# A change to a kernel

A Trainium2 kernel in Tile. Each change is traced through the code before it is run; then its result is given, and at the end why.

## The inputs

From the reference program:

~~~python
D_MODEL = 1024
BATCH = 1
SEQ = 2048
DEPTH = 2
DEC_BATCH = 8
DEC_SEQ = 8
PAST_LEN = 16384
PAGE_SIZE = 128
N_MIXERS = 2
N_LAYERS_A = (DEPTH + N_MIXERS - 1) // N_MIXERS
N_LAYERS_B = DEPTH // N_MIXERS
A_HEADS = 8
A_DK = 128
A_DV = 128
A_QK = A_HEADS * A_DK
A_VW = A_HEADS * A_DV
A_CONV_CH = 2 * A_QK + A_VW
CONV_W = 4
A_PROJ = A_CONV_CH + A_VW + 2 * A_HEADS
B_HEADS = 4
B_DK = 256
B_DV = 512
B_QK = B_HEADS * B_DK
B_VW = B_HEADS * B_DV
B_PROJ = 2 * B_QK + 2 * B_VW
CHUNK = 64
ROPE_BASE = 10000.0
EPS = 1e-6
F32 = jnp.float32
kernel_name = 'hybrid_gdn_retention_step'
_drawn_inputs = setup_inputs
def setup_inputs(seed: int = 0) -> dict:
    key = jax.random.key(seed)
    ks = jax.random.split(key, 16)
    nrm = jax.random.normal
    dt = jnp.exp(jax.random.uniform(ks[8], (N_LAYERS_A, A_HEADS), F32,
                                    math.log(1e-3), math.log(1e-1)))
    return {
        'x_prompt': nrm(ks[0], (BATCH, SEQ, D_MODEL), F32),
        'x_sample': nrm(ks[1], (DEC_BATCH, DEC_SEQ, D_MODEL), F32),
        'state_gdn_ssm': 0.1 * nrm(ks[2], (N_LAYERS_A, DEC_BATCH, A_HEADS, A_DK, A_DV), F32),
        'state_gdn_conv': nrm(ks[3], (N_LAYERS_A, DEC_BATCH, CONV_W - 1, A_CONV_CH), F32),
        'state_ret': 0.1 * nrm(ks[4], (N_LAYERS_B, DEC_BATCH, B_HEADS, B_DK, B_DV), F32),
        'norm_w': 1.0 + 0.02 * nrm(ks[5], (DEPTH, D_MODEL), F32),
        'w_in_a': nrm(ks[6], (N_LAYERS_A, D_MODEL, A_PROJ), F32) * D_MODEL ** -0.5,
        'conv_w_a': nrm(ks[7], (N_LAYERS_A, CONV_W, A_CONV_CH), F32) * CONV_W ** -0.5,
        'a_log_a': jnp.log(jax.random.uniform(ks[9], (N_LAYERS_A, A_HEADS), F32, 1.0, 16.0)),
        'dt_bias_a': dt + jnp.log(-jnp.expm1(-dt)),
        'onorm_a': 1.0 + 0.02 * nrm(ks[10], (N_LAYERS_A, A_DV), F32),
        'w_out_a': nrm(ks[11], (N_LAYERS_A, A_VW, D_MODEL), F32) * A_VW ** -0.5,
        'w_in_b': nrm(ks[12], (N_LAYERS_B, D_MODEL, B_PROJ), F32) * D_MODEL ** -0.5,
        'onorm_b': 1.0 + 0.02 * nrm(ks[13], (N_LAYERS_B, B_HEADS, B_DV), F32),
        'w_out_b': nrm(ks[14], (N_LAYERS_B, B_VW, D_MODEL), F32) * B_VW ** -0.5,
        'final_norm_w': 1.0 + 0.02 * nrm(ks[15], (D_MODEL,), F32),
    }
def setup_inputs(seed=0):
    import zlib
    import numpy as np
    out = dict(_drawn_inputs(seed))
    spreads = {}
    factors = {'onorm_a': 3.314, 'onorm_b': 6.04, 'final_norm_w': 2.848}
    for name, (base, spread) in spreads.items():
        noise = np.random.default_rng([zlib.crc32(name.encode()), seed]).standard_normal(out[name].shape)
        drawn = base * np.exp(spread * noise) if base else spread * noise
        out[name] = __import__('jax').numpy.asarray(drawn.astype(out[name].dtype))
    for name, factor in factors.items():
        out[name] = (out[name] * factor).astype(out[name].dtype)
    return out
~~~

## The kernel

This version passes the check below. Parts that the changes do not touch are left out, as marked.

~~~python
import math
from contextlib import ExitStack
import numpy as np
import concourse.bass as bass
import concourse.tile as tile
from concourse import mybir
from concourse._compat import with_exitstack
F32 = mybir.dt.float32
F32R = mybir.dt.float32r
AF = mybir.ActivationFunctionType
ALU = mybir.AluOpType
SEQ = 2048
D = 1024
NS = 64
AH = 8
BH = 4
EPS = 1e-6
TB = 512
PAST = 16384.0
_OUTS = lambda S: [
    ("yT", (D, S + NS)),
    ("ssm_p", (AH, 128, 128)),
# ... lines 23 to 28 left out
class _Pipe:
    def __init__(self):
        self.t = 0.0
        self.tasks = []
    def add(self, gen, prio, deps=(), lat=0.0):
        k = _Task(gen, prio, [d for d in deps if d is not None and not d.done], self.t + lat)
        self.tasks.append(k)
        return k
    def _runnable(self):
        return [k for k in self.tasks if all(d.done for d in k.deps)]
    def _step(self, k):
        try:
            k.ready = self.t + next(k.gen)
        except StopIteration:
            k.done = True
            self.tasks.remove(k)
    def pump(self):
        while True:
            c = [k for k in self._runnable() if k.ready <= self.t]
            if not c:
                return
            self._step(min(c, key=lambda k: (k.prio, k.ready)))
    def wait(self, *ks):
        for k in ks:
            while k is not None and not k.done:
                self.pump()
                if not k.done:
                    self.t = max(self.t, min(x.ready for x in self._runnable()))
    def drain(self):
        while self.tasks:
            self.wait(self.tasks[0])
class _Task:
    def __init__(self, gen, prio, deps, ready):
        self.gen, self.prio, self.deps, self.ready, self.done = gen, prio, deps, ready, False
@with_exitstack
def tile_hybrid(ctx: ExitStack, tc: tile.TileContext, a: dict, S: int):
    nc = tc.nc
    V, ACT, PL = nc.vector, nc.scalar, nc.gpsimd
    NB = S // TB
    SBO = 2
    XC = TB + NS
    pipe = _Pipe()
    def mm(out, lhsT, rhs, start=True, stop=True):
        ins = nc.tensor.matmul(out, lhsT, rhs, start=start, stop=stop)
        n = rhs.free_size()
        pipe.t += (max(0.4167 * n, 107.0) if rhs.dtype == F32R else max(1.667 * n, 110.0)) / 1000.0
        if PIN:
            tc.keep_in_program_order(ins)
    def tr(out, x):
        p = x.shape[0]
        ins = nc.tensor.transpose(out, x, ident[:p, :p])
        pipe.t += 0.11
        if PIN:
            tc.keep_in_program_order(ins)
    cst = ctx.enter_context(tc.tile_pool(name="cst", bufs=1))
    sb = ctx.enter_context(tc.tile_pool(name="sb", bufs=1))
    dr = ctx.enter_context(tc.tile_pool(name="dr", bufs=1, space=bass.MemoryType.DRAM))
    ab = ctx.enter_context(tc.tile_pool(name="ab", bufs=1))
    ps = ctx.enter_context(tc.tile_pool(name="ps", bufs=1, space=bass.MemoryType.PSUM))
    def pp(name):
        return ps.tile([128, 512], F32, tag="pp", bufs=3, name=name)
    def pf(name):
        return ps.tile([128, 512], F32, tag="f", bufs=2, name=name)
    def pc(name):
        return ps.tile([128, 512], F32, tag="c", bufs=2, name=name)
    def po(name):
        return ps.tile([128, 512], F32, tag="o", bufs=1, name=name)
    def until(task):
        while task is not None and not task.done:
            yield 0.3
    v3 = lambda t, b: t.rearrange("p (a b) -> p a b", b=b)
    blk = lambda t: t.rearrange("p (g s) -> p g s", s=32)[:, :, 0:8]
    oct_ = lambda t: t.rearrange("p (g s) -> p g s", s=8)
    x1p_d = dr.tile([D, S + NS], F32, name="x1p_d")
    x1_d = dr.tile([D, S + NS], F32, name="x1_d")
    def const(name, shape, src, pool=cst):
        t = pool.tile(list(shape), F32, name=name)
        nc.sync.dma_start(t, src)
        return t
    ident = const("ident", (128, 128), a["masks"][:, 0, :])
    ones = const("ones", (128, 128), a["masks"][:, 1, :])
    nw = const("nw", (128, 2, 8), a["norm_w"])
    fnw = const("fnw", (128, 8), a["fnw"])
    mhalf = cst.tile([128, 8], F32, name="mhalf")
    phalf = cst.tile([128, 8], F32, name="phalf")
    PL.memset(mhalf, -0.5)
    PL.memset(phalf, 0.5)
    ssB = cst.tile([128, NB, 4], F32, name="ssB")
    ssBs = cst.tile([64, 1], F32, name="ssBs")
    def wload(src):
        raw = sb.tile([128, 1024], F32, tag="wraw", bufs=2, name="wraw")
        nc.sync.dma_start(raw, src)
        w = sb.tile([128, 2, 1024], F32R, tag="w", bufs=2, name="w")
        ACT.copy(w[:, 0, :], raw)
        V.tensor_tensor(w[:, 1, :], raw, w[:, 0, :].bitcast(F32), op=ALU.subtract)
        return w
    def split(hi, lo, x):
        ACT.copy(hi, x)
        V.tensor_tensor(lo, x, hi.bitcast(F32), op=ALU.subtract)
    PASSES = ((0, 0), (0, 1), (1, 0))
    def proj(wk, xk, nk, width, name="pp"):
        ss = [(0, width)] if width <= 512 else [(0, width // 2), (width // 2, width)]
        pst = [pp(name) for _ in ss]
        for k in range(nk):
            for i, (wl, xl) in enumerate(PASSES):
                for (s, e), p in zip(ss, pst):
                    mm(p[:, : e - s], wk(k, wl), xk(k, xl)[:, s:e],
                       start=(k == 0 and i == 0), stop=(k == nk - 1 and i == 2))
            if k < nk - 1:
                pipe.pump()
        return [(p, s, e) for (s, e), p in zip(ss, pst)]
    def colproj2(srcs, xk, width):
        ws = [wload(c) for c in srcs]
        h = width // 2
        if width <= 512:
            pst = [[(pp("pp2"), 0, width)] for _ in srcs]
        else:
            pst = [[(pp("pp2"), 0, h), (pp("pp2"), h, width)], [(pp("pp2"), 0, h), (pc("pp2"), h, width)]]
        for k in range(8):
            for w, out in zip(ws, pst):
                for i, (wl, xl) in enumerate(PASSES):
                    for p, s, e in out:
                        mm(p[:, : e - s], w[:, wl, k * 128 : (k + 1) * 128], xk(k, xl)[:, s:e],
                           start=(k == 0 and i == 0), stop=(k == 7 and i == 2))
            if k < 7:
                pipe.pump()
        return pst
    def colproj(src, xk, width):
        w = wload(src)
        return proj(lambda k, wl: w[:, wl, k * 128 : (k + 1) * 128], xk, 8, width)
    def pieces(pst, lo, hi):
        out = []
        for p, s, e in pst:
            l, h = max(s, lo), min(e, hi)
            if l < h:
                out.append((p[:, l - s : h - s], l - lo, h - lo))
        return out
    def rstd_of(ms, out, rows, n):
        V.tensor_scalar(ms, ms, 1.0 / D, EPS, op0=ALU.mult, op1=ALU.add)
        PL.tensor_tensor(out, ms, mhalf[:rows, :n], op=ALU.pow)
    def bcast_rstd(r, rs, name):
        rb = sb.tile([128, XC], F32, tag="rb", name=name)
        p = pp("rbp")
        for c in range(4):
            dg = sb.tile([128, 128], F32, tag="dg", bufs=2, name="dg")
            V.tensor_scalar(dg, ident, r[:, c : c + 1], None, op0=ALU.mult)
            mm(p[:, c * 128 : (c + 1) * 128], ones, dg)
        ACT.copy(rb[:, :TB], p)
        if rs is not None:
            p = pp("rbs")
            dg = sb.tile([128, 128], F32, tag="dg", bufs=2, name="dgs")
            V.tensor_scalar(dg[:64, :64], ident[:64, :64], rs, None, op0=ALU.mult)
            mm(p[:, :NS], ones[:64, :], dg[:64, :64])
            ACT.copy(rb[:, TB:], p[:, :NS])
        return rb
    def build_xn(src, n, layer, rb, width):
        xn = []
        for k in range(8):
            xs = sb.tile([128, XC], F32, tag="xst", bufs=3, name="xs")
            nc.sync.dma_start(xs[:, :TB], src[k * 128 : (k + 1) * 128, n * TB : (n + 1) * TB])
            if width > TB:
                nc.sync.dma_start(xs[:, TB:], src[k * 128 : (k + 1) * 128, S : S + NS])
            t = sb.tile([128, XC], F32, tag="tmp", bufs=2, name="xt")
            V.scalar_tensor_tensor(t[:, :width], xs[:, :width], nw[:, layer, k : k + 1], rb[:, :width],
                                   op0=ALU.mult, op1=ALU.mult)
            x = sb.tile([128, 2, XC], F32R, tag=f"xn{k}", name=f"xn{k}")
            split(x[:, 0, :width], x[:, 1, :width], t[:, :width])
            xn.append(x)
        return xn
    sa = ExitStack()
    pa = sa.enter_context(tc.tile_pool(name="pa", bufs=1))
    dA = ctx.enter_context(tc.tile_pool(name="dA", bufs=2, space=bass.MemoryType.DRAM))
# ... lines 201 to 205 left out
    slot = const("slot", (128, 5), a["slot"], pa)
# ... lines 207 to 213 left out
    tail = pa.tile([128, 24, 3], F32, name="tail")
    PL.memset(tail, 0.0)
    CS = pa.tile([128, 24, NS], F32, name="CS")
    ZS = pa.tile([128, AH, NS], F32, name="ZS")
    OGS = pa.tile([128, AH, NS], F32, name="OGS")
    Sst = []
    for g in range(4):
        s = pa.tile([128, 2, 128], F32, name=f"Sst{g}")
        PL.memset(s, 0.0)
        Sst.append(s)
    stA = [None, None]
    def stats_A(n, samp, cs):
        if cs[0] == 0:
            stA[0] = sb.tile([128, 8], F32, tag="ss", bufs=2, name="ss")
            stA[1] = sb.tile([128, 8], F32, tag="rr", bufs=2, name="rr")
        ss, rr = stA
        for c in cs:
            xt = sb.tile([128, 1024], F32, tag="wraw", bufs=2, name="xnat")
            r0 = n * TB + c * 128
            nc.sync.dma_start(xt, a["x_nat"][r0 : r0 + 128, :])
            ACT.activation(xt, xt, AF.Square, accum_out=ss[:, c : c + 1])
        if cs[-1] == 3:
            rstd_of(ss[:, 0:4], rr[:, 0:4], 128, 4)
            if samp:
                xt = sb.tile([128, 1024], F32, tag="wraw", bufs=2, name="xnat")
                nc.sync.dma_start(xt[:64], a["x_nat"][S : S + NS, :])
                ACT.activation(xt[:64], xt[:64], AF.Square, accum_out=ss[:64, 4:5])
                rstd_of(ss[:64, 4:5], rr[:64, 4:5], 64, 1)
    def gates(ba, nq, samp, out):
        N8 = nq * 8
        def sm(name, keep=False):
            tag = ("s_" if samp and keep else "g_") + name
            return pa.tile([128, 4, 8], F32, tag=tag, bufs=1 if samp or not keep else 2, name=name)[:, :nq, :]
        fl = lambda t: t.rearrange("p q h -> p (q h)")
        bc = lambda t: t.unsqueeze(1).to_broadcast([128, nq, 8])
        yield 3.0
        gp = v3(pf("gp"), 128)
        for q in range(nq):
            tr(gp[:, q, :40], ba[:40, q * 128 : (q + 1) * 128])
        gt = pa.tile([128, 4, 40], F32, tag="gt", name="gt")[:, :nq, :]
        V.tensor_copy(gt, gp[:, :nq, :40])
        bb, aa = gt[:, :, 0:8], gt[:, :, 32:40]
        beta, xa, ax, e, u = sm("beta", True), sm("xa"), sm("ax"), sm("e"), sm("u")
        lu, nd, g = sm("lu"), sm("nd"), sm("g")
        V.tensor_tensor(xa, aa, bc(dtb), op=ALU.add)
# ... lines 259 to 266 left out
        V.scalar_tensor_tensor(lu, xa, 0.0, lu, op0=ALU.max, op1=ALU.add)
# ... lines 268 to 276 left out
        mm(gs[:, 1, :N8], onesS if samp else ones, fl(g))
        G, ks, eGl = sm("G", True), sm("ks", True), None
        V.tensor_copy(fl(G), gs[:, 0, :N8])
        V.tensor_tensor(fl(ks), gs[:, 1, :N8], fl(G), op=ALU.subtract)
        ACT.activation(ks, ks, AF.Exp)
        if not samp:
            eGl = sm("eGl", True)
            ACT.activation(fl(eGl), gs[:, 1, :N8], AF.Exp)
        yield 1.5
        gtp = pf("gtp")
        tr(gtp[:N8, :128], fl(G))
        gr = pa.tile([32, 128], F32, tag="gr", name="gr")
        V.tensor_copy(gr[:N8], gtp[:N8, :128])
        Gd = dA.tile([4, 8, 128], F32, tag="Gds" if samp else "Gd", name="Gd")
# ... lines 291 to 294 left out
    def norms(sq):
        npz = pf("npz")
        for u in range(8):
            mm(npz[:, u : u + 1], sq[:, u, :], ones[:, 0:1])
        n2 = pa.tile([128, 8], F32, tag="n2", bufs=2, name="n2")
        V.tensor_scalar(n2, npz[:, 0:8], EPS, None, op0=ALU.add)
        return n2
    def front_k(x, gt, nq, hsl, samp):
        nh = hsl.stop - hsl.start
        QK = x.QK
        u8 = lambda t: v3(t, nh)
        Gb = ab.tile([128, 8, 128], F32, tag="gd", bufs=2, name="Gb")
        for q in range(nq):
            nc.sync.dma_start(Gb[:, q * nh : (q + 1) * nh, :], gt["Gd"][q, hsl].partition_broadcast(128))
        dec = ab.tile([128, 8, 128], F32, tag="gd", bufs=2, name="dec")
# ... lines 310 to 312 left out
        rc = pa.tile([128, 8], F32, tag="rc", bufs=2, name="rc")
        V.reciprocal(rc, n2)
        Bv = pa.tile([128, 8], F32, tag="Bv", bufs=2, name="Bv")
        V.tensor_tensor(u8(Bv), gt["beta"][:, :, hsl], u8(rc), op=ALU.mult)
        nk = pa.tile([128, 8], F32, tag="nk", bufs=2, name="nk")
        PL.tensor_tensor(nk, n2, phalf, op=ALU.pow)
        kds = pa.tile([128, 8], F32, tag="kds", bufs=2, name="kds")
        V.tensor_tensor(u8(kds), gt["ks"][:, :, hsl], u8(Bv), op=ALU.mult)
        X = ab.tile([128, 8, 128], F32, tag="X", bufs=2, name="X")
# ... lines 322 to 336 left out
        if samp:
            x.el = pa.tile([128, 8, 4], F32, tag="el", name="el")
            V.tensor_copy(x.el.unsqueeze(3), Gb.rearrange("p u (g s) -> p u g s", s=32)[:, :, :, 7:8])
        x.X, x.dec, x.Gb, x.nk, x.kds = X, dec, Gb, nk, kds
    def front_x(x, samp):
        X = x.X
        sl = dA.tile([4, 8, 32, 32], F32, tag="sl", name="sl")
# ... lines 344 to 346 left out
        LP = ab.tile([128, 32, 32], F32, tag="LP", name="LP")
        VP = pa.tile([128, 32, 8], F32, tag="VP", name="VP")
# ... lines 349 to 352 left out
        for m in range(nst):
            n = nst - m
            ncol = m // 4 + 1
            tm = pa.tile([128, 256], F32, tag="tm", name="tm")
# ... lines 357 to 361 left out
        XP = pa.tile([128, 8, 32], F32, tag="XP", name="XP")
        ACT.copy(XP, VP.rearrange("p r c -> p c r"))
        sx = dA.tile([32, 8, 4, 32], F32, tag="sx", name="sx")
# ... lines 365 to 370 left out
        if samp:
            yield LAT_SUBS
            return
        VD = pa.tile([128, 8, 64], F32, tag="VD", name="VD")
        PL.memset(VD[0:32, :, 32:64], 0.0)
# ... lines 376 to 378 left out
        Pb = pa.tile([128, 8, 64], F32, tag="Pb", name="Pb")
# ... lines 380 to 407 left out
    def front_q(x):
        QK, dec, Gb, kds = x.QK, x.dec, x.Gb, x.kds
        Am = pa.tile([128, 8, 128], F32, tag="Am", name="Am")
        Kd = pa.tile([128, 8, 128], F32, tag="Kd", name="Kd")
# ... lines 412 to 414 left out
        eq = pa.tile([128, 8], F32, tag="eq", bufs=2, name="eq")
# ... lines 416 to 430 left out
    def front_v(x, VTq):
        vn = pa.tile([128, 8, 128], F32, tag="vn", name="vn")
        for q in range(2):
# ... lines 434 to 438 left out
            for u in range(4):
                tr(tp[:, u, :], VTu(u))
            V.tensor_tensor(vn[:, q4], tp, x.nk[:, q4].unsqueeze(2).to_broadcast([128, 4, 128]), op=ALU.mult)
            yield 1.0
        x.vn = vn
    posts = [None, None]
    def post(gen):
        posts.append(pipe.add(gen, 1, [posts[-1]]))
    def gdn_on(o, u0, x):
        ss = pa.tile([128, 2], F32, tag="oss", bufs=2, name="oss")
        on = pa.tile([128, 2, 128], F32, tag="on", bufs=2, name="on")
        for j in range(2):
            ACT.activation(on[:, j, :], o[:, j, :], AF.Square, scale=128.0 ** -0.5, accum_out=ss[:, j : j + 1])
        so = pa.tile([128, 2], F32, tag="so", bufs=2, name="so")
        PL.tensor_tensor(so, ss, x.eq[:, u0 : u0 + 2], op=ALU.add)
        PL.tensor_tensor(so, so, mhalf[:, :2], op=ALU.pow)
        V.tensor_tensor(on, o, so.unsqueeze(2).to_broadcast([128, 2, 128]), op=ALU.mult)
        return on
    def gdn_post(on, fin):
        yield LAT_O
        oT = v3(pc("oT"), 128)
        for j in range(2):
            tr(oT[:, j, :], on[:, j, :])
        fin(oT)
    def chain(n, g, x, Z, gt, OG):
        eGl = gt["eGl"]
        hsl = slice(2 * g, 2 * g + 2)
        S_ = Sst[g]
        QK, X, Am, Kd, vn = x.QK, x.X, x.Am, x.Kd, x.vn
        for c in range(4):
            u0 = 2 * c
            ks = v3(pc("ks")[:, :256], 128)
            for hh in range(2):
                mm(ks[:, hh, :], QK[:, u0 + hh, 0, :], S_[:, hh, :])
            cy = pa.tile([128, 2, 128], F32, tag="cy", name="cy")
            V.tensor_tensor(cy, vn[:, u0 : u0 + 2, :], ks, op=ALU.subtract)
            yield LAT_C
            yp = v3(pc("yp")[:, :256], 128)
            for hh in range(2):
                mm(yp[:, hh, :], X[:, u0 + hh, :], cy[:, hh, :])
            o = v3(po("o")[:, :256], 128)
            for hh in range(2):
                mm(o[:, hh, :], QK[:, u0 + hh, 1, :], S_[:, hh, :], start=(hh == 0), stop=False)
            V.tensor_tensor(S_, S_, eGl[:, c, hsl].unsqueeze(2).to_broadcast([128, 2, 128]), op=ALU.mult)
            y = pa.tile([128, 2, 128], F32, tag="y", name="y")
            ACT.copy(y, yp)
            yield LAT_C
            ds = v3(pc("ds")[:, :256], 128)
            for hh in range(2):
                mm(ds[:, hh, :], Kd[:, u0 + hh, :], y[:, hh, :])
            V.tensor_tensor(S_, S_, ds, op=ALU.add)
            for hh in range(2):
                mm(o[:, hh, :], Am[:, u0 + hh, :], y[:, hh, :], start=False, stop=(hh == 1))
            yield from until(posts[-2])
            on = gdn_on(o, u0, x)
            def fin(oT, c=c):
                og = pa.tile([128, 2, 128], F32, tag="og", bufs=2, name="og")
                tk = slice(c * 128, (c + 1) * 128)
                V.scalar_tensor_tensor(og, oT[:, 0:2], onA[:, 0:1], Z[:, :, tk], op0=ALU.mult, op1=ALU.mult)
                r = 2 * (g % 2)
                for j in range(2):
                    split(OG[r + j][:, 0, tk], OG[r + j][:, 1, tk], og[:, j, :])
# ... lines 501 to 504 left out
    def sample_qkv(s, x):
        QK = ab.tile([128, 8, 2, 128], F32, tag="QK", bufs=3, name="QKs")
        PL.memset(QK, 0.0)
        for u in range(8):
            half, h = u // 4, 4 * s + u % 4
            tok = slice(32 * half, 32 * half + 32)
            PL.tensor_copy(blk(QK[:, u, 1, :]), oct_(CS[:, h, tok]))
            PL.tensor_copy(blk(QK[:, u, 0, :]), oct_(CS[:, 8 + h, tok]))
        x.QK = QK
    def sample_v(s, q):
        VT = pa.tile([128, TB], F32, tag="acc", bufs=2, name="VTs")
        VT = v3(VT, 128)
        PL.memset(VT, 0.0)
        for u in range(4):
            PL.tensor_copy(blk(VT[:, u, :]), oct_(CS[:, 16 + 4 * s + u, 32 * q : 32 * q + 32]))
        return lambda u: VT[:, u, :]
    def chain_s(s, x):
        QK, X, Am, Kd, vn = x.QK, x.X, x.Am, x.Kd, x.vn
        for up in range(4):
# ... lines 524 to 528 left out
            for j in range(2):
                st = sb.tile([128, XC], F32, tag="xst", bufs=3, name="S4")
                st = v3(st[:, :TB], 128)
                nc.sync.dma_start(st, a["state_ssm"][bs, 4 * s + (u0 + j) % 4].rearrange("g k v -> k g v"))
                S4.append(st)
            yield 3.0
            ks = v3(pc("ks")[:, :256], 128)
            o = v3(po("o")[:, :256], 128)
            for j in range(2):
# ... lines 538 to 540 left out
                for b in range(4):
                    r = slice(32 * b, 32 * b + 32)
                    mm(o[r, j, :], QK[:, u0 + j, 1, r], S4[j][:, b, :], start=(j == 0), stop=False)
            cy = pa.tile([128, 2, 128], F32, tag="cy", name="cy")
            V.tensor_tensor(cy, vn[:, u0 : u0 + 2, :], ks, op=ALU.subtract)
            yield LAT_C
            yp = v3(pc("yp")[:, :256], 128)
            for j in range(2):
                mm(yp[:, j, :], X[:, u0 + j, :], cy[:, j, :])
            y = pa.tile([128, 2, 128], F32, tag="y", name="y")
            ACT.copy(y, yp)
            yield LAT_C
            for j in range(2):
                mm(o[:, j, :], Am[:, u0 + j, :], y[:, j, :], start=False, stop=(j == 1))
            yield from until(posts[-2])
            on = gdn_on(o, u0, x)
            for j in range(2):
                st = S4[j]
                ye = pa.tile([128, TB], F32, tag="acc", bufs=2, name="ye")
# ... lines 560 to 563 left out
                yield 1.0
                ds = v3(pc("dss"), 128)
                mm(ds, Kd[:, u0 + j, :], ye)
                V.tensor_tensor(st, st, ds, op=ALU.add)
                nc.sync.dma_start(a["ssm_s"][bs, 4 * s + (u0 + j) % 4].rearrange("g k v -> k g v"), st)
            def fin(oT, u0=u0, tok=tok):
                for j in range(2):
                    h = 4 * s + (u0 + j) % 4
                    V.scalar_tensor_tensor(oct_(OGS[:, h, tok]), blk(oT[:, j, :]), onA[:, 0:1],
                                           oct_(ZS[:, h, tok]), op0=ALU.mult, op1=ALU.mult)
            post(gdn_post(on, fin))
    def conv_tile(pst, ct, dst, samp):
        p = pa.tile([128, 3 + TB], F32, tag="cp", bufs=2, name="cp")
        acc = pa.tile([128, TB], F32, tag="acc", bufs=2, name="acc")
# ... lines 578 to 585 left out
        if samp:
            (ap, _, _), = pieces(pst, TB, XC)
            q = pa.tile([128, 8, 11], F32, tag="cps", name="cps")
# ... lines 589 to 591 left out
            as_ = pa.tile([128, 8, 8], F32, tag="as", name="as_")
# ... lines 593 to 597 left out
    def outproj_A(n, r, OG):
        width = XC if n == SBO else TB
        acc = pa.tile([128, XC], F32, tag="ssacc", name="ssacc") if r == 1 else None
# ... lines 601 to 603 left out
        for cp in range(4):
            w = wload(a["w_out_a"][r, cp])
            for ci in range(2):
                ct = 2 * cp + ci
                pst = proj(lambda k, wl: w[:, wl, (ci * 4 + k) * 128 : (ci * 4 + k + 1) * 128],
                           lambda k, xl: OG[k][:, xl, :], 4, width)
                rows = slice(ct * 128, (ct + 1) * 128)
                src = a["xT"] if r == 0 else x1p_d
                dst = x1p_d if r == 0 else x1_d
                xs = sb.tile([128, XC], F32, tag="xst", bufs=3, name="xr")
                nc.sync.dma_start(xs[:, :TB], src[rows, n * TB : (n + 1) * TB])
                if width > TB:
                    nc.sync.dma_start(xs[:, TB:], src[rows, S : S + NS])
                for p, s, e in pst:
                    V.tensor_tensor(xs[:, s:e], xs[:, s:e], p[:, : e - s], op=ALU.add)
# ... lines 619 to 626 left out
    def sqsum(acc, x, k):
        if k == 0:
            ACT.activation(acc, x, AF.Square)
        else:
            t = sb.tile([128, XC], F32, tag="tmp", bufs=2, name="sqt")
            t = t[:, : acc.shape[1]]
            ACT.activation(t, x, AF.Square)
            V.tensor_tensor(acc, acc, t, op=ALU.add)
    def colsum(acc, n, samp):
        p = pf("csum")
        for c in range(4):
            mm(p[:, c : c + 1], acc[:, c * 128 : (c + 1) * 128], ones[:, 0:1])
        V.tensor_copy(ssB[:, n, :], p[:, 0:4])
        if samp:
            mm(p[:64, 4:5], acc[:, TB:XC], ones[:, 0:1])
            V.tensor_copy(ssBs, p[:64, 4:5])
        yield 0.0
    pend = []
    groups = []
    stats_A(0, True, range(4))
    rb = bcast_rstd(stA[1], stA[1][:64, 4:5], "rbA")
    last = dict(fk=None, fx=None, fq=None, ch=None)
    def add_front(x, gt, nq, hsl, samp):
        x.fk = pipe.add(front_k(x, gt, nq, hsl, samp), 3, [x.g, last["fq"]], LAT_E)
        x.fx = pipe.add(front_x(x, samp), 2, [x.fk, last["fx"]])
        last["fx"] = x.fx
    def add_fq(x):
        x.fq = pipe.add(front_q(x), 4, [x.fk, last["ch"]], LAT_E)
        last["fq"] = x.fq
    for n in range(NB):
        samp = n == 0
        width = XC if samp else TB
        xn = build_xn(a["xT"], n, 0, rb, width)
        xk = lambda k, xl: xn[k][:, xl, :]
        first = None
        if samp:
            pst = colproj(a["w_ba"], xk, width)
        else:
            pst, first = colproj2([a["w_ba"], a["w_in_a"][8]], xk, width)
        ba = sb.tile([128, XC], F32, tag="tmp", bufs=2, name="ba")
        for ap, s, e in pieces(pst, 0, TB):
            V.tensor_copy(ba[:40, s:e], ap[:40])
        gt = {}
        gtask = pipe.add(gates(ba, 4, False, gt), 0)
        if samp:
            bas = pa.tile([64, 2, 4, 32], F32, tag="bas", name="bas")
# ... lines 673 to 675 left out
            gts = {}
            gtask_s = pipe.add(gates(bas.rearrange("p q g s -> p (q g s)"), 2, True, gts), 0, [gtask])
        for g in range(4):
            x = Grp()
            x.samp = False
            if len(groups) >= 2:
                pipe.wait(groups[-2].ch)
            groups.append(x)
            x.g = gtask
            x.QK = ab.tile([128, 8, 2, 128], F32, tag="QK", bufs=3, name="QK")
            QKv = x.QK.rearrange("p (c h) t d -> p c h t d", h=2)
            for hh in range(2):
                pst = first or colproj(a["w_in_a"][8 + 2 * g + hh], xk, width)
                first = None
                conv_tile(pst, 8 + 2 * g + hh, QKv[:, :, hh, 0, :], samp)
                pipe.pump()
            hsl = slice(2 * g, 2 * g + 2)
            add_front(x, gt, 4, hsl, False)
            for hh in range(2):
                pst = colproj(a["w_in_a"][2 * g + hh], xk, width)
                conv_tile(pst, 2 * g + hh, QKv[:, :, hh, 1, :], samp)
                pipe.pump()
            add_fq(x)
            if len(groups) >= 2:
                pipe.wait(groups[-2].fv)
            VT = pa.tile([128, 2, TB], F32, tag="VT", name="VT")
            for hh in range(2):
                pst = colproj(a["w_in_a"][16 + 2 * g + hh], xk, width)
                if g == 1 and n + 1 < NB:
                    stats_A(n + 1, False, [hh])
                conv_tile(pst, 16 + 2 * g + hh, v3(VT[:, hh, :], 128), samp)
                pipe.pump()
            x.fv = pipe.add(front_v(x, lambda q, VT=VT: lambda u: VT[:, u % 2, (2 * q + u // 2) * 128 : (2 * q + u // 2 + 1) * 128]),
                            4, [x.fq], LAT_E)
            if len(groups) >= 2:
                pipe.wait(groups[-2].ch)
                pipe.wait(posts[-1])
            Z = pa.tile([128, 2, TB], F32, tag="Z", name="Z")
            for hh in range(2):
                pst = colproj(a["w_in_a"][24 + 2 * g + hh], xk, width)
                if g == 1 and n + 1 < NB:
                    stats_A(n + 1, False, [2 + hh])
                    if hh == 1:
                        rb = bcast_rstd(stA[1], None, "rbA")
# ... lines 720 to 730 left out
            if g % 2 == 0:
                OG = [ab.tile([128, 2, XC], F32R, tag=f"OG{k}", name=f"OG{k}") for k in range(4)]
            x.ch = pipe.add(chain(n, g, x, Z, gt, OG), 0, [x.fv, x.fx, last["ch"]])
            last["ch"] = x.ch
            if g == 0 and n in (SBO - 1, SBO):
                y = Grp()
                y.samp = True
                s = n + 1 - SBO
                sample_qkv(s, y)
                y.g = gtask_s
                add_front(y, gts, 2, slice(4 * s, 4 * s + 4), True)
                add_fq(y)
                y.fv = pipe.add(front_v(y, lambda q, s=s: sample_v(s, q)), 4, [y.fq])
                y.ch = pipe.add(chain_s(s, y), 1, [y.fv, y.fx, last["ch"]])
                last["ch"] = y.ch
            if g % 2 == 1:
                pend.append((n, g // 2, OG, x.ch))
        if samp:
            nc.sync.dma_start(a["conv_s"], cst_in)
    def finish_A():
        while pend:
            pn, pr, pOG, ptask = pend.pop(0)
            pipe.wait(ptask)
            pipe.wait(posts[-1])
            outproj_A(pn, pr, pOG)
        pipe.drain()
        nc.sync.dma_start(a["conv_p"].rearrange("c p j -> p c j"), tail)
        sa.close()
    gam = a["gam"]
    B = Grp()
    def open_B():
        finish_A()
        pb = ctx.enter_context(tc.tile_pool(name="pb", bufs=1))
        B.pb = pb
        B.rmask = const("rmask", (128, 4, 128), a["rmask"], pb)
        B.rsc = const("rsc", (128, 4, 3), a["rsc"], pb)
        B.kms = const("kms", (64, 4, 8), a["kms"], pb)
        S23 = ab.tile([128, 2, 2, 512], F32, tag="QK", bufs=3, name="S23")
        B.S = [pb.tile([128, 2, 512], F32, name=f"Sr{h}") for h in range(2)] + [S23[:, 0], S23[:, 1]]
        B.xas = pb.tile([128, 8, NS], F32, name="xas")
        nc.sync.dma_start(B.xas, x1_d[:, S : S + NS].rearrange("(k p) t -> p k t", p=128))
    onB = const("onB", (128, 4, 4), a["onorm_b"])
    def rope(pair, c, sn, outs, lo, hi, v=lambda t: t):
        for (p0, s, e), (p1, _, _) in zip(pieces(pair[0], lo, hi), pieces(pair[1], lo, hi)):
            n = e - s
            for out, (f0, f1), op in ((outs[0], (c, sn), ALU.subtract), (outs[1], (sn, c), ALU.add)):
                t = [sb.tile([128, XC], F32, tag="tmp", bufs=2, name="rt")[:, :n] for _ in range(2)]
                V.tensor_tensor(t[0], p0, f0[:, s:e], op=ALU.mult)
                V.tensor_tensor(t[1], p1, f1[:, s:e], op=ALU.mult)
                V.tensor_tensor(out(s, e), v(t[0]), v(t[1]), op=op)
    def ret_on(o, h, col):
        pb = B.pb
        ss = pb.tile([128, 1], F32, tag="oss", bufs=2, name="oss")
        on = pb.tile([128, 512], F32, tag="on", name="on")
        ACT.activation(on, o, AF.Square, scale=512.0 ** -0.5, accum_out=ss)
        so = pb.tile([128, 1], F32, tag="so", bufs=2, name="so")
        PL.tensor_tensor(so, ss, B.rsc[:, h, col : col + 1], op=ALU.add)
        PL.tensor_tensor(so, so, mhalf[:, :1], op=ALU.pow)
        ACT.activation(on, o, AF.Copy, scale=so)
        return on
    def ret_post(on, fin):
        yield LAT_O
        oT = v3(pf("oT"), 128)
        for d in range(4):
            tr(oT[:, d, :], on[:, d * 128 : (d + 1) * 128])
        fin(oT)
    def ret_prompt(n, h, QR, KR, Vt, GT, OG):
        pb, S_ = B.pb, B.S[h]
        gC = float(gam[h] ** 128)
        for c in range(4):
# ... lines 801 to 805 left out
            Kt = pb.tile([128, 2, 256], F32R, tag="Kt", bufs=2, name="Kt")
# ... lines 807 to 812 left out
            A = pb.tile([128, 128], F32, tag="A", bufs=2, name="A")
            Ah = pb.tile([128, 2, 128], F32R, tag="Ah", bufs=2, name="Ah")
            V.tensor_tensor(A, ap, B.rmask[:, h, :], op=ALU.mult)
            split(Ah[:, 0], Ah[:, 1], A)
            yield 2.5
            o = pc("o")
            if not first:
                for k in range(2):
                    mm(o, QR[:, k, tk], S_[:, k, :], start=(k == 0), stop=False)
            for i, (al, vl) in enumerate(PASSES):
                mm(o, Ah[:, al], Vt[:, c, vl], start=(first and i == 0), stop=(i == 2))
# ... lines 824 to 833 left out
            def fin(oT, tk=tk):
                og = sb.tile([128, XC], F32, tag="tmp", bufs=2, name="og")
                og = v3(og[:, :TB], 128)
                V.tensor_tensor(og, oT, GT[:, :, tk], op=ALU.mult)
                for d in range(4):
                    split(OG[d][:, 0, tk], OG[d][:, 1, tk], og[:, d, :])
# ... lines 840 to 843 left out
    def ret_sample(h, QRs, KRs, Vsh, GTs, OG, rms):
        pb = B.pb
# ... lines 846 to 849 left out
        As = sb.tile([128, XC], F32, tag="tmp", bufs=2, name="As")[:64, :256]
        V.tensor_tensor(As, ap, rms, op=ALU.mult)
        Ash = pb.tile([64, 2, 256], F32R, tag="Ash", name="Ash")
# ... lines 853 to 856 left out
        kTs = pb.tile([64, 256], F32, tag="kTs", name="kTs")
        V.tensor_copy(kTs, kT[:64, :256])
        loads = []
        def load(i):
            st = pb.tile([128, 512], F32, tag="st", bufs=2, name="st")
            nc.sync.dma_start(st, a["state_ret"][i // 2, h, (i % 2) * 128 : (i % 2 + 1) * 128, :])
            loads.append(st)
        load(0)
        yield 3.0
        for half in range(2):
            o = pc("os")
            for i, (al, vl) in enumerate(PASSES):
                mm(o, Ash[:, al, half * 128 : (half + 1) * 128], Vsh[:, vl], start=(i == 0), stop=False)
            for b4 in range(4):
                b = half * 4 + b4
                r = slice(32 * b4, 32 * b4 + 32)
                Kt = pb.tile([64, 2, 256], F32R, tag="Kt", bufs=2, name="Kts")
# ... lines 874 to 876 left out
                for k in range(2):
# ... lines 878 to 881 left out
                    mm(o[r], QRs[:, k, half * 128 + 32 * b4 : half * 128 + 32 * b4 + 32], st,
                       start=False, stop=(k == 1))
                    p = po("ps") if k == 0 else pf("ps")
                    for i, (al, vl) in enumerate(PASSES):
# ... lines 886 to 890 left out
            def fin(oT, half=half):
                og = pb.tile([128, 4, 32], F32, tag="ogs", name="ogs")
                V.tensor_tensor(og.rearrange("p d (g t) -> p d g t", t=8),
                                oT.rearrange("p d (g s) -> p d g s", s=32)[:, :, :, 0:8],
                                GTs[:, :, 32 * half : 32 * half + 32].rearrange("p d (g t) -> p d g t", t=8),
                                op=ALU.mult)
                cs = slice(TB + 32 * half, TB + 32 * half + 32)
                for d in range(4):
                    split(OG[d][:, 0, cs], OG[d][:, 1, cs], og[:, d, :])
            post(ret_post(on, fin))
    def outproj_B(h, OG, xa, width, acc):
        sacc = B.pb.tile([128, 256], F32, tag="rms", name="sacc")[:, :NS] if h == 0 and width > TB else None
        for cp in range(4):
            w = wload(a["w_out_b"][h, cp])
            for ci in range(2):
                ct = 2 * cp + ci
                pst = proj(lambda k, wl: w[:, wl, (ci * 4 + k) * 128 : (ci * 4 + k + 1) * 128],
                           lambda k, xl: OG[k][:, xl, :], 4, width)
                for p, s, e in pieces(pst, 0, TB):
                    V.tensor_tensor(xa[:, ct, s:e], xa[:, ct, s:e], p, op=ALU.add)
# ... lines 911 to 920 left out
    def final(n, xa, acc):
        p = pf("csum")
        ss = sb.tile([128, 8], F32, tag="ss", bufs=2, name="ss")
        rr = sb.tile([128, 8], F32, tag="rr", bufs=2, name="rr")
        for c in range(4):
            mm(p[:, c : c + 1], acc[:, c * 128 : (c + 1) * 128], ones[:, 0:1])
        V.tensor_copy(ss[:, 0:4], p[:, 0:4])
        rstd_of(ss[:, 0:4], rr[:, 0:4], 128, 4)
        yield 3.0
        rb = bcast_rstd(rr, None, "rbF")
# ... lines 931 to 934 left out
    def final_s(acc):
        pb = B.pb
        p = pf("csums")
        ss = sb.tile([128, 8], F32, tag="ss", bufs=2, name="ss")[:64, :1]
        rr = sb.tile([128, 8], F32, tag="rr", bufs=2, name="rr")[:64, :1]
        mm(p[:64, 0:1], acc, ones[:, 0:1])
        V.tensor_copy(ss, p[:64, 0:1])
        rstd_of(ss, rr, 64, 1)
        yield 3.0
        dg = sb.tile([128, 128], F32, tag="dg", bufs=2, name="dgs")
# ... lines 945 to 948 left out
        rb = pb.tile([128, 2, NS], F32, tag="KRs", name="rbS")[:, 0]
# ... lines 950 to 953 left out
    def ret_rb(n):
        ss = sb.tile([128, 8], F32, tag="ss", bufs=2, name="ss")
        rr = sb.tile([128, 8], F32, tag="rr", bufs=2, name="rr")
        V.tensor_copy(ss[:, 0:4], ssB[:, n, :])
        rstd_of(ss[:, 0:4], rr[:, 0:4], 128, 4)
        V.tensor_copy(ss[:64, 4:5], ssBs)
        rstd_of(ss[:64, 4:5], rr[:64, 4:5], 64, 1)
        return bcast_rstd(rr, rr[:64, 4:5], "rbB")
    pendB = []
    css = cst.tile([128, 2, NS], F32, name="css")
# ... lines 964 to 967 left out
    def flush_B():
        (pn, ph, pOG, pxa, pw, ptask) = pendB.pop(0)
        pipe.wait(ptask)
        pipe.wait(posts[-1])
        acc = sb.tile([128, XC], F32, tag="rb", name="facc") if ph == 3 else None
        outproj_B(ph, pOG, pxa, pw, acc)
        if ph == 3:
            return pipe.add(final(pn, pxa, acc), 2, lat=2.0)
        return ftask
    for n in range(NB):
        xk = lambda k, xl: xn[k][:, xl, :]
        for h in range(4):
            start = n == 0 and h == 0
            samp = (3 - h) * NB // 4 == n
            width = XC if samp else TB
            pb = None if start else B.pb
            if start:
                pipe.wait(groups[-3].ch)
            GT = ab.tile([128, 4, TB], F32, tag="QK", bufs=3, name="GT")
            if samp:
                QRs = pb.tile([128, 2, 256], F32, tag="QRs", name="QRs")
                KRs = pb.tile([128, 2, NS], F32, tag="KRs", name="KRs")
                GTs = pb.tile([128, 4, NS], F32, tag="GTs", name="GTs")
                PL.memset(QRs, 0.0)
                rms = pb.tile([64, 256], F32, tag="rms", name="rms")
                nc.sync.dma_start(rms, a["rms"][:, h, :])
            ahead = []
            for d in range(4):
                if h == 0 and d == 0:
                    ahead = colproj2([a["w_qkg"][16 + 4 * h + j] for j in range(2)], xk, width)
                pst = ahead.pop(0) if ahead else colproj(a["w_qkg"][16 + 4 * h + d], xk, width)
                for p, s, e in pieces(pst, 0, TB):
                    ACT.activation(GT[:, d, s:e], p, AF.Silu)
                V.tensor_scalar(GT[:, d, :], GT[:, d, :], onB[:, h, d : d + 1], None, op0=ALU.mult)
                if samp:
                    (p, _, _), = pieces(pst, TB, XC)
                    ACT.activation(GTs[:, d, :], p, AF.Silu)
                    V.tensor_scalar(GTs[:, d, :], GTs[:, d, :], onB[:, h, d : d + 1], None, op0=ALU.mult)
                pipe.pump()
            for kind in range(2):
                pair = []
                for j in range(2):
                    pair.append(colproj(a["w_qkg"][kind * 8 + 2 * h + j], xk, width))
                    pipe.pump()
                if start and kind == 0:
                    pipe.wait(groups[-2].ch)
                    pipe.wait(groups[-1].fq)
                    pipe.wait(groups[-1].fx)
                if h == 0 and kind == 0:
                    cs = ab.tile([128, 2, TB], F32, tag="LP", name="cs")
                    nc.sync.dma_start(cs, a["rope"][:, :, n * TB : (n + 1) * TB])
                dst = ab.tile([128, 2, TB], F32, tag=("X", "gd")[kind], bufs=2, name=("QR", "KR")[kind])
                rope(pair, cs[:, 0], cs[:, 1], [(lambda s, e, j=j: dst[:, j, s:e]) for j in range(2)], 0, TB)
                if kind == 0:
                    QR = dst
                else:
                    KR = dst
                if samp:
                    if kind == 0:
                        f = [(lambda s, e, j=j: QRs[:, j].rearrange("p (b s) -> p b s", s=32)[:, :, 0:8])
                             for j in range(2)]
                        rope(pair, css[:, 0], css[:, 1], f, TB, XC, oct_)
                    else:
                        rope(pair, css[:, 0], css[:, 1], [(lambda s, e, j=j: KRs[:, j, s:e]) for j in range(2)], TB, XC)
                pipe.pump()
            if start:
                open_B()
                pb = B.pb
            if h == 3 and n + 1 < NB:
                rb = ret_rb(n + 1)
            pipe.wait(lastret)
            Vt = pb.tile([128, 4, 2, 512], F32R, tag="Vt", name="Vt")
            pv = [pp("pv"), pp("pv"), pp("pv"), pc("pv")]
            pvs = po("pvs") if samp else None
            for kp in range(4):
                w = wload(a["w_v"][h, kp])
                for kk in range(2):
                    k = 2 * kp + kk
                    wk = slice(kk * 512, (kk + 1) * 512)
                    for i, (xl, wl) in enumerate(PASSES):
                        for c in range(4):
                            mm(pv[c], xn[k][:, xl, c * 128 : (c + 1) * 128], w[:, wl, wk],
                               start=(k == 0 and i == 0), stop=(k == 7 and i == 2))
                        if samp:
                            mm(pvs[:64], xn[k][:, xl, TB:XC], w[:, wl, wk],
                               start=(k == 0 and i == 0), stop=(k == 7 and i == 2))
                    pipe.pump()
            for c in range(4):
                split(Vt[:, c, 0], Vt[:, c, 1], pv[c])
            if samp:
                Vsh = pb.tile([64, 2, 512], F32R, tag="Vsh", name="Vsh")
                split(Vsh[:, 0], Vsh[:, 1], pvs[:64])
            if h == 3 and n + 1 < NB:
                nxt = build_xn(x1_d, n + 1, 1, rb, XC)
            end = n == NB - 1 and h == 3
            if pendB and not end:
                ftask = flush_B()
            if h == 0:
                pipe.wait(ftask)
                xa = pb.tile([128, 8, TB], F32, tag="xa", name="xa")
                for k in range(8):
                    rows = slice(k * 128, (k + 1) * 128)
                    nc.sync.dma_start(xa[:, k, :], x1_d[rows, n * TB : (n + 1) * TB])
            if end:
                OG = [sb.tile([128, 2, XC], F32R, tag=f"xn{k}", name=f"OG{k}") for k in range(4)]
            else:
                OG = [ab.tile([128, 2, XC], F32R, tag=f"OG{k}", name=f"OG{k}") for k in range(4)]
            lastret = pipe.add(ret_prompt(n, h, QR, KR, Vt, GT, OG), 0, [lastret], 2.0)
            if samp:
                lastret = pipe.add(ret_sample(h, QRs, KRs, Vsh, GTs, OG, rms), 0, [lastret])
            pendB.append((n, h, OG, xa, width, lastret))
        if n + 1 < NB:
            xn = nxt
    while pendB:
        flush_B()
    pipe.drain()
PIN = False
LAT_E = 5.0
LAT_SUB = 32.0
LAT_SUBS = 12.0
LAT_M = 1.5
LAT_C = 1.5
LAT_O = 4.0
LAT_ST = 3.5
def _consts(S):
    i = np.arange(128)
    f = np.float32
    same = (i[:, None] // 32) == (i[None, :] // 32)
    up = i[:, None] <= i[None, :]
    masks = np.zeros((128, 7, 128), f)
    masks[:, 0] = np.eye(128, dtype=f)
    masks[:, 1] = 1.0
    masks[:, 2] = np.where(up, 0.0, -1e30)
    masks[:, 3] = np.where(up & same, 0.0, -1e30)
    masks[:, 4] = up
    masks[:, 5] = up & same
    masks[:, 6] = same
    slot = np.zeros((128, 5), f)
    slot[i, i // 32] = 1.0
    slot[:, 4] = (i % 32) < 8
    vinit = np.zeros((128, 32, 8), f)
    r = np.arange(32)
    for s in range(4):
        for c in range(8):
            vinit[32 * s : 32 * s + 32, 4 * c + s, c] = 1.0
    lg = np.log(f(1.0) - f(2.0) ** (f(-5.0) - np.arange(4, dtype=f))).astype(np.float64)
    gam = np.exp(lg)
    rmask = np.zeros((128, 4, 128), f)
    rsc = np.zeros((128, 4, 3), f)
    kms = np.zeros((64, 4, 8), f)
    rms = np.zeros((64, 4, 256), f)
    j = np.arange(64)
# ... lines 1120 to 1132 left out
    pos = np.concatenate([np.arange(S, dtype=f), np.tile(f(PAST) + np.arange(8, dtype=f), 8)])
    ang = (pos[None, :] * inv[:, None]).astype(f).astype(np.float64)
    rope = np.stack([np.cos(ang), np.sin(ang)], 1).astype(f)
    return dict(masks=masks, slot=slot, vinit=vinit, rmask=rmask, rsc=rsc, kms=kms, rms=rms, rope=rope), gam
def kernel(**inputs):
    import concourse.bacc as _bacc
    from concourse.bass_utils import run_bass_kernel_spmd as _run
    S = SEQ
# ... lines 1141 to 1144 left out
    wia = g["w_in_a"][0]
    ktile = lambda w: w.reshape(8, 128, -1, 128).transpose(2, 1, 0, 3)
    w_ba = np.zeros((D, 128), np.float32)
    w_ba[:, 0:8] = wia[:, 4096:4104]
# ... lines 1149 to 1153 left out
    arrays = dict(
# ... lines 1155 to 1157 left out
        w_out_a=g["w_out_a"][0].reshape(2, 4, 128, 4, 2, 128).transpose(0, 3, 2, 4, 1, 5).reshape(2, 4, 128, 1024),
        w_qkg=ktile(wqkg).reshape(32, 128, 1024),
        w_v=wv.transpose(3, 0, 2, 1, 4).reshape(4, 4, 128, 1024),
        w_out_b=g["w_out_b"][0].reshape(4, 4, 128, 4, 2, 128).transpose(0, 3, 2, 4, 1, 5).reshape(4, 4, 128, 1024),
# ... lines 1162 to 1170 left out
    )
    nc = _bacc.Bacc("TRN2", target_bir_lowering=False, num_devices=1)
    feed, aps = {}, {}
    for k, v in arrays.items():
        v = np.ascontiguousarray(v)
        feed["in_" + k] = v
        aps[k] = nc.dram_tensor("in_" + k, v.shape, mybir.dt.from_np(v.dtype), kind="ExternalInput").ap()
    for k, shape in _OUTS(S):
        aps[k] = nc.dram_tensor("out_" + k, shape, F32, kind="ExternalOutput").ap()
# ... lines 1180 to 1184 left out
    y = np.ascontiguousarray(yT.T)
    return (
        y[:S].reshape(1, S, D),
        y[S:].reshape(8, 8, D),
# ... lines 1189 to 1196 left out
~~~

## The check

Each version is built for the chip and then run in the instruction-level simulator with its race detector on. The run must end, and the outputs must be finite and agree with the reference within bounds. A version can fail by a data race, a semaphore race, a deadlock, NaN or inf, wrong values, a read of memory that it has not written, or a refusal by the build. The simulator fills memory that was never written with NaN and refuses most reads of bytes that still belong to an earlier tile. Tile gives a tile its slot at its first write; tiles of one tag take their slots in the order in which the code first writes them, while other ready work may be reordered; a deadlock over slots is found when the kernel is built.

## Change 1, to the kernel above

~~~diff
--- before.py
+++ after.py
@@ -1081,7 +1081,7 @@
     while pendB:
         flush_B()
     pipe.drain()
-PIN = False
+PIN = True
 LAT_E = 5.0
 LAT_SUB = 32.0
 LAT_SUBS = 12.0
~~~

### Trace

1. The diff has one hunk: `PIN = False` becomes `PIN = True`. Both `mm` and `tr` read it, so `tc.keep_in_program_order(ins)` now runs after every matmul and transpose. No tile, tag, shape, index or explicit semaphore is altered. Touched indirectly are all waits for slots of the PSUM tags `pp` (bufs 3), `f` (2), `c` (2), `o` (1) and of the SBUF tiles that TensorE reads. The helper's body is not printed. By its name and argument, each TensorE instruction is held behind those traced before it.

2. New data hazards? A pinned order follows the order in which the code writes the instructions, so each tile's reads and writes keep their meaning. No access is added, and dependencies between engines are still tracked. No race or change of values follows from this. The Trainium skill's page on TensorE says that matmuls start and complete in program order, so the pinned stream is also legal for the engine.

3. The remaining question is slots. A tile gets its slot at its first write, and that slot is freed only after all accesses of the earlier tile. Under pinning, a matmul waiting for a slot stops every later matmul. The fault would be a first write whose slot is freed only after a matmul written later.

4. PSUM tile `o` in `chain`: `mm(o..., start=(hh == 0), stop=False)`, a yield, the `Am` matmuls, then `gdn_on`. The next `o` is written in the next trip of c, after `gdn_on` has read the old one. Chains are serialised by `last["ch"]`. This stays within one buffer.

5. Tile `on` in `gdn_on` has bufs 2 and is transposed later, in `gdn_post`. At c=2, `until(posts[-2])` waits for the post of c=0 before the third `on` is written. The two slots suffice in traced order.

6. Could `final` ask for a `pp` tile while `pv` holds three? `flush_B` returns the `final` task for ph == 3 at the next n with h == 0, and `pipe.wait(ftask)` follows directly, after that pass's `pv` has been split. The next `pv` comes later, so there is no overlap here.

7. Could `ye` (tag `acc`, bufs 2) be crowded out during `yield 1.0`? One `conv_tile` writes one `acc`, and then a further projection pumps at each k. That gives two live tiles, which fits. The rest of `conv_tile` is left out.

8. Phase B, the pairs for `rope`. `samp = (3 - h) * NB // 4 == n` with NB=4 holds first at n=0, h=3, so width = XC = 576. `colproj` calls `proj`, where width > 512 gives `ss = [(0, 288), (288, 576)]` and two `pp` tiles. The loop over j calls it twice before `rope`: A0, A1 for j=0 and B0, B1 for j=1. That is four live tiles on three slots.

9. First trips for j=0: A0 and A1 fill and complete. For j=1, k=0, i=0, the inner `for (s, e), p in zip(ss, pst)` writes B0 (the third slot), then B1. B1 is the fourth tile and needs A0's slot, since earlier `pp` tiles free no more than the three slots.

10. When is A0 freed? Its reads are in `rope`, piece 0: `V.tensor_tensor(t[0], p0, ...)`, for both outputs. The second output's `t[0]` is a third `tmp` tile on two slots, so it waits for the first output's combining op, which reads `t[1]`, made from `p1` = B0. B0 is readable only after its last matmul at k=7, i=2 with stop. So A0's last read requires all 24 matmuls of B0.

11. Without pinning, this closes: B0's remaining matmuls pass B1's blocked first one, piece 0 of `rope` runs, A0 is freed, and B1 then runs. With pinning, B0's second matmul (k=0, i=1) is traced after B1's first, which waits for A0, which waits for B0's k=7. That is a cycle. Pumped tasks add instructions but cannot free A0.

12. A middle case, h=2 at n=1, and the last, h=0 at n=3, repeat the pattern for both kinds. With width 512 each pair takes two `pp` tiles and fits. In phase A, each XC projection goes to its own `conv_tile` before the next, so two tiles suffice there.

13. Left-out lines in several generators may hide more overlaps, but the cycle in steps 8 to 11 rests on printed lines. It needs no particular timing, only that the helper pins as its name says. Slots are assigned during the build, so a deadlock there is forecast ahead of any simulated result.

Verdict before the run: it deadlocks (chance of passing: 4 in 100).

### Result

The version deadlocked.

~~~text
DeadlockException: Deadlock detected!
Tile dg_19219 (needed by I-19220, InstTensorScalarPtr from kernel.py::174) is waiting for a slot of tag 'dg' (without tag= or offset=, a tile's tag is its name) of pool 'sb' (bufs=2); all of that tag's slots are held by dg_19213, dg_19216.
Tile cs_20070 (needed by I-20071, InstDMACopy from kernel.py::1018) is waiting for a slot of tag 'LP' of pool 'ab' (bufs=1); all of that tag's slots are held by cs_16557.
Tile QRs_21503 (needed by I-21506, InstMemset from kernel.py::991) is waiting for a slot of tag 'QRs' (without tag= or offset=, a tile's tag is its name) of pool 'pb' (bufs=1); all of that tag's slots are held by QRs_18469.
Tile xs_19412 (needed by I-19413, InstDMACopy from kernel.py::188) is waiting for a slot of tag 'xst' of pool 'sb' (bufs=3); all of that tag's slots are held by xs_19388, xs_19396, xs_19404.
Tile st_19937 (needed by I-19938, InstDMACopy from kernel.py::862) is waiting for a slot of tag 'st' (without tag= or offset=, a tile's tag is its name) of pool 'pb' (bufs=2); all of that tag's slots are held by st_19872, st_19893.
Tile xa_20745 (needed by I-20746, InstDMACopy from kernel.py::1070) is waiting for a slot of tag 'xa' (without tag= or offset=, a tile's tag is its name) of pool 'pb' (bufs=1); all of that tag's slots are held by xa_16971.
Tile rms_21507 (needed by I-21508, InstDMACopy from kernel.py::993) is waiting for a slot of tag 'rms' (without tag= or offset=, a tile's tag is its name) of pool 'pb' (bufs=1); all of that tag's slots are held by rms_18473.
Tile pp_18982 (needed by I-18984, InstMatmult from kernel.py::72) is waiting for a slot of tag 'pp' (without tag= or offset=, a tile's tag is its name) of pool 'ps' (bufs=3); all of that tag's slots are held by pp_18926, pp_18927, pp_18981.
[cut]
~~~

## Trying a fix

Steps 8 to 11 found it: pp_18982 is B1, first written by `mm` (kernel.py::72), and pp_18926, pp_18927, pp_18981 are A0, A1, B0. The cut message's other printed waits lie later. A repair must make each XC pair fit three slots.

~~~diff
--- before.py
+++ after.py
@@ -127,7 +127,11 @@
         V.tensor_tensor(lo, x, hi.bitcast(F32), op=ALU.subtract)
     PASSES = ((0, 0), (0, 1), (1, 0))
-    def proj(wk, xk, nk, width, name="pp"):
-        ss = [(0, width)] if width <= 512 else [(0, width // 2), (width // 2, width)]
-        pst = [pp(name) for _ in ss]
+    def proj(wk, xk, nk, width, name="pp", out=None):
+        if out is None:
+            ss = [(0, width)] if width <= 512 else [(0, width // 2), (width // 2, width)]
+            pst = [pp(name) for _ in ss]
+        else:
+            ss = [(s, e) for _, s, e in out]
+            pst = [p for p, _, _ in out]
         for k in range(nk):
             for i, (wl, xl) in enumerate(PASSES):
@@ -154,7 +158,7 @@
                 pipe.pump()
         return pst
-    def colproj(src, xk, width):
+    def colproj(src, xk, width, out=None):
         w = wload(src)
-        return proj(lambda k, wl: w[:, wl, k * 128 : (k + 1) * 128], xk, 8, width)
+        return proj(lambda k, wl: w[:, wl, k * 128 : (k + 1) * 128], xk, 8, width, out=out)
     def pieces(pst, lo, hi):
         out = []
@@ -1007,6 +1011,10 @@
             for kind in range(2):
                 pair = []
+                both = pp("ppb") if samp else None
                 for j in range(2):
-                    pair.append(colproj(a["w_qkg"][kind * 8 + 2 * h + j], xk, width))
+                    out = None
+                    if samp:
+                        out = [(pp("pp"), 0, XC - 256), (both[:, 256 * j : 256 * j + 256], XC - 256, XC)]
+                    pair.append(colproj(a["w_qkg"][kind * 8 + 2 * h + j], xk, width, out))
                     pipe.pump()
                 if start and kind == 0:
~~~

Each XC pair now takes three `pp` tiles: 320 columns each, and one bank shared by two 256-column halves, filling its 512. No first write waits for a later matmul. The second group's `start` clears bits only after the first group has stopped, as between the columns of `npz`. PSUM still totals eight banks. A pumped task that takes `pp` in a left-out line, or another overlap hidden later in phase B, could still deadlock; passing is likelier. Chance of passing: 77 in 100.

The patched version passed the check.

The run confirms that three `pp` slots suffice for each `rope` pair with `PIN` on, and that phase B hides no second deadlock; the patched version was not run on a chip. It cures the fault and leaves the change whole. It gives up the even split of 288 columns, and reading the first call's half of the shared bank while the second call writes its own. No other place needs mending. "A repair must make each XC pair fit three slots" is too strict: by the same rule, writing all of B0's matmuls before B1's first would also break the cycle, since A0's release would then need only matmuls written before the blocked one. That repair was not run.

## Why change 1 failed

The deciding rule is the check's: a tile takes its slot at its first write. Under a pinned order, that slot must not depend on a matmul written after the one that waits for it. The order itself comes from `tc.keep_in_program_order(ins)`. With `PIN = False` the same four tiles passed, because B0's matmuls could go ahead of B1's blocked first one.

On a chip. The build stops while the instructions are being ordered, so no program exists and nothing reaches a chip.

The trace in hindsight. The forecast was right, by the right cause. Steps 8 to 11 decided it; recounted, 8 × 3 = 24 matmuls for B0, and four tiles on three slots.

Step 12 is false in "each XC projection goes to its own `conv_tile`": `a["w_ba"]` at n=0 has its first 512 columns copied into `ba`, and `outproj_A` at n=2 adds its pieces into `xs`. These printed reads still come before the next projection. The sample columns of `a["w_ba"]` and the `Z` projections at n=0 (`a["w_in_a"][24 + 2 * g + hh]`) are read in left-out lines, so for them the step is not shown by the printed code.

The result settles that the helper really orders the matmuls, which step 1 took from its name. Step 7 rested partly on left-out lines of `conv_tile`. The trace named no second fault, and the patched version met none.

To carry over. When TensorE instructions are pinned to code order, count for each PSUM tag, and for each SBUF tag whose tiles a pinned instruction waits for, the tiles first written before the oldest is fully read. If they exceed `bufs`, check whether that oldest tile's release needs the blocked TensorE instruction itself or one written after it.
